# A change to a kernel

A Trainium2 kernel in raw Bass. Each change is traced through the code before it is run; then its result is given, and at the end why.

## The inputs

From the reference program:

~~~python
D_MODEL = 1024
BATCH = 1
SEQ = 256
DEPTH = 2
CTX_LEN = 256
GRID_W = 64
W_A = D_MODEL // 4
A_GROUPS = 4
A_CHUNK = 128
W_B = D_MODEL // 4
CONV_W = 3
HEAD_DIM = 64
W_C = D_MODEL // 2
N_HEADS = W_C // HEAD_DIM
N_KV = 2
WINDOW = 128
BLOCK = 128
MIX_WIDTH = W_A + W_B + W_C
ROPE_BASE = 10000.0
QUARTER = HEAD_DIM // 4
ATTN_SCALE = HEAD_DIM ** -0.5
EPS = 1e-6
SPLITS = (W_A, 2 * W_A, 2 * W_A + W_B, 2 * W_A + 2 * W_B, 2 * W_A + 3 * W_B,
          2 * W_A + 3 * W_B + W_C, 2 * W_A + 3 * W_B + W_C + N_KV * HEAD_DIM)
KV_START = 2 * W_A + 3 * W_B + W_C
IN_COLS = KV_START + 2 * N_KV * HEAD_DIM
N_EXPERTS = 16
N_GROUPS = 4
EXPERTS_PER_GROUP = N_EXPERTS // N_GROUPS
TOP_K = 2
D_EXPERT = 512
kernel_name = "hybrid_parallel_mixer_diffusion_trunk"
_drawn_inputs = setup_inputs
def setup_inputs(seed: int = 0) -> dict:
    key = jax.random.key(seed)
    ks = jax.random.split(key, 24)
    f32 = jnp.float32
    def nrm(k, shape, s):
        return jax.random.normal(k, shape, f32) * s
    return {
        "x": nrm(ks[0], (BATCH, SEQ, D_MODEL), 1.0),
        "c": nrm(ks[1], (BATCH, D_MODEL), 1.0),
        "ctx": nrm(ks[2], (BATCH, CTX_LEN, D_MODEL), 1.0),
        "c_ctx": nrm(ks[3], (D_MODEL,), 1.0),
        "w_mod": nrm(ks[4], (DEPTH, D_MODEL, 6 * D_MODEL), 0.5 * D_MODEL ** -0.5),
        "b_mod": nrm(ks[5], (DEPTH, 6 * D_MODEL), 0.02),
        "norm1_g": 1.0 + nrm(ks[6], (DEPTH, D_MODEL), 0.02),
        "norm2_g": 1.0 + nrm(ks[7], (DEPTH, D_MODEL), 0.02),
        "w_in": nrm(ks[8], (DEPTH, D_MODEL, IN_COLS), D_MODEL ** -0.5),
        "gmlp_g": 1.0 + nrm(ks[9], (DEPTH, W_A), 0.02),
        "w_s": nrm(ks[10], (DEPTH, A_GROUPS, A_CHUNK, A_CHUNK), A_CHUNK ** -0.5),
        "b_s": nrm(ks[11], (DEPTH, A_GROUPS, A_CHUNK), 0.02),
        "conv_w": nrm(ks[12], (DEPTH, CONV_W, W_B), CONV_W ** -0.5),
        "attn_sink": nrm(ks[13], (DEPTH, N_HEADS), 0.5),
        "w_out": nrm(ks[14], (DEPTH, MIX_WIDTH, D_MODEL), MIX_WIDTH ** -0.5),
        "router_w": nrm(ks[15], (D_MODEL, N_EXPERTS), D_MODEL ** -0.5),
        "router_b": nrm(ks[16], (N_EXPERTS,), 0.01),
        "w_gate": nrm(ks[17], (DEPTH, N_EXPERTS, D_MODEL, D_EXPERT), D_MODEL ** -0.5),
        "w_up": nrm(ks[18], (DEPTH, N_EXPERTS, D_MODEL, D_EXPERT), D_MODEL ** -0.5),
        "w_down": nrm(ks[19], (DEPTH, N_EXPERTS, D_EXPERT, D_MODEL), D_EXPERT ** -0.5),
        "final_g": 1.0 + nrm(ks[20], (D_MODEL,), 0.02),
    }
def setup_inputs(seed=0):
    import zlib
    import numpy as np
    out = dict(_drawn_inputs(seed))
    spreads = {}
    factors = {'gmlp_g': 6.049, 'b_s': 8.0, 'attn_sink': 21.756, 'final_g': 8.779}
    for name, (base, spread) in spreads.items():
        noise = np.random.default_rng([zlib.crc32(name.encode()), seed]).standard_normal(out[name].shape)
        drawn = base * np.exp(spread * noise) if base else spread * noise
        out[name] = __import__('jax').numpy.asarray(drawn.astype(out[name].dtype))
    for name, factor in factors.items():
        out[name] = (out[name] * factor).astype(out[name].dtype)
    return out
~~~

## The kernel

This version passes the check below. Parts that the changes do not touch are left out, as marked.

~~~python
from contextlib import ExitStack
import numpy as np
import concourse.bass as bass
from concourse import mybir
F32 = mybir.dt.float32
I32 = mybir.dt.int32
U32 = mybir.dt.uint32
ALU = mybir.AluOpType
ACT = mybir.ActivationFunctionType
AX = mybir.AxisListType.X
P = 128
MB = 1 << 20
# ... lines 13 to 15 left out
SLOTS = 32
# ... lines 17 to 43 left out
    before = (np.arange(n_experts)[None, :] < np.arange(n_experts + 1)[:, None]).reshape(1, -1)
    return np.concatenate([i < j, np.ones((P, P)), np.tile(before, (P, 1))], axis=1).astype(np.float32)
class Stage:
    def __init__(self, sem, total):
        self.sem, self.total = sem, total
    def at(self, layer, n):
        return layer * self.total + n
# ... lines 51 to 61 left out
        self.eng, self.sem, self.n = eng, sem, 0
# ... lines 63 to 66 left out
    def link(self, ins):
        self.eng.wait_ge(self.sem, self.inc(ins))
# ... lines 69 to 71 left out
def hybrid_trunk(nc, x, c, ctx, c_ctx, w_mod, b_mod, norm1_g, norm2_g, w_in, gmlp_g, w_s, b_s,
                 conv_w, attn_sink, w_out, router_w, router_b, w_gate, w_up, w_down, final_g,
                 consts, rconsts, out):
    DEPTH, D, _ = w_mod.shape
# ... lines 76 to 81 left out
    W_C = NH * HD
# ... lines 83 to 88 left out
    SCALE = HD ** -0.5
# ... lines 90 to 92 left out
    NX, NALL = 2, 4
    MODW = 6 * D
    NTILE = 2 * NALL * P // SLOTS + 2 * NE + 4
    AHEAD = P // SLOTS
    Q = D // AHEAD
# ... lines 98 to 104 left out
    NLAST = 3
    YZ = (2 * NE - NLAST) * SLOTS // P
# ... lines 107 to 109 left out
    with es:
        def sb(name, shape, dt=F32):
            return es.enter_context(nc.sbuf_tensor(name, shape, dt))
        def sem(name):
            return es.enter_context(nc.semaphore(name))
# ... lines 115 to 118 left out
        ysort = nc.dram_tensor("y_by_expert", [(NTILE + NLAST) * SLOTS, D], F32).ap()
        SLOT = 2 * KD * FE + KF * D
        big = sb("weight_ring", [P, RING * SLOT])
        xres = sb("residual", [P, NALL, D])
        ybuf = sb("conv_y", [P, D])
        vbuf = sb("gmlp_v", [P, D])
        qkbuf = sb("qk_tokens", [P, NALL * (W_C + 256) + NALL * P])
# ... lines 126 to 148 left out
        wtk = sb("gate_weights", [P, 2, NALL])
# ... lines 150 to 153 left out
        def gate_half(l, e, n, hf):
            if l + 1 == DEPTH and isinstance(e, int) and e == 2:
                apart = xres[:, NX:NALL, :].rearrange("p t n -> p (t n)") if hf == 0 else qtbuf[:, 2048:4096]
# ... lines 157 to 164 left out
        def up_rows(l, e, n, k0, k1):
            if l + 1 == DEPTH and isinstance(e, int) and e == 2 + RING and k1 <= HK:
                return xres[:, 0:NX, :].rearrange("p t n -> p (t n)").rearrange("p (k f) -> p k f", k=HK)[:, k0:k1, :]
# ... lines 168 to 182 left out
        def scale2(l, s):
            return work(l, 2048 * s, 1024) if NT[l] == NALL else qkbuf[:, 2048:3072]
# ... lines 185 to 188 left out
        def xt_high(l, t):
            a = 512 * t if NT[l] == NALL else 1024 + 512 * t
            return qkbuf[:, a:a + 512]
        def router_scaled(l, s):
            two = qkbuf[:, 2048:2304] if NT[l] == NALL else work(l, 12032, 256)
# ... lines 194 to 233 left out
            return big[:, 4096:6144] if pair == LATE else work(0, 10240, 2048)
        def ybuf2(t, k):
            if t < NX:
                return slot(1, 10240 + 1024 * t, 1024)
            if t == NALL - 1:
                return qtbuf[:, 3072:4096]
            a = 4096 + 1024 * (2 * t + k)
            return big[:, a:a + 1024]
        def ylow(t):
            return slot(1, KD * (W_C + KV2) + 1024 * t, 1024)
        rt0 = 8192
        def chosen_experts(l):
            return work(l, rt0 + 896, (NALL + 1) * NE)
        QW = W_C + 256
        qk = qkbuf[:, 0:NALL * QW].rearrange("p (t n) -> p t n", t=NALL)
        vv = qkbuf[:, NALL * QW:NALL * QW + NALL * P].rearrange("p (t n) -> p t n", t=NALL)
        vt = vbuf[:, :].rearrange("p (t n) -> p t n", t=NALL)
        yc = ybuf[:, :].rearrange("p (j t) -> p j t", j=2)
        rows = qtbuf[:, 0:P]
        ws_raw = qtbuf[:, P:P + 512].rearrange("p (h q) -> p h q", h=A_GROUPS)
        qT = qtbuf[:, 0:2048].rearrange("p (b t) -> p b t", b=4)
        kT = qtbuf[:, 2048:3072].rearrange("p (v t) -> p v t", v=NKV)
        inv_rows = qtbuf[:, 3072:3584].rearrange("p (h d) -> p h d", h=NH)
        inv_cols = qtbuf[:, 3584:4096]
        probt = [qkbuf[:, i * 1024:(i + 1) * 1024].rearrange("p (r k q) -> p r k q", r=2, k=4) for i in range(2)]
        h2 = qtbuf[:, :].rearrange("p (t n) -> p t n", t=NALL)
        hrow = [qkbuf[:, (4 + i) * Q:(5 + i) * Q] for i in range(2)]
# ... lines 261 to 267 stand in the diff
        place_diag = qkbuf[:, 0:512]
        gate_diag = qkbuf[:, 1024:1536]
        hits = qkbuf[:, 1024:1536].rearrange("p (k t) -> p k t", k=2)
        slots_equal = qkbuf[:, 1024:1792].rearrange("p (k t s) -> p k t s", k=2, t=NALL)
        onehot = qkbuf[:, 640:704].rearrange("p (t s) -> p t s", t=NX)
        equal = qkbuf[:, 704:832].rearrange("p (k t s) -> p k t s", k=2, t=NX)
        ones = qkbuf[:, 832:960]
        place_rows = qkbuf[:, 2304:2816].rearrange("p (k t) -> p k t", k=2)
        gate_rows = qkbuf[:, 2816:3328].rearrange("p (k t) -> p k t", k=2)
        spread = qkbuf[:, 3328:3584]
        late_equal = qkbuf[:, 2560:2560 + 4 * NLAST * SLOTS].rearrange("p (k t s) -> p k t s", k=2, t=NX)
        late_onehot = qkbuf[:, 0:2 * NLAST * SLOTS].rearrange("p (t s) -> p t s", t=NX)
        late_spread = [qkbuf[:, 2560 + 256 * i:2816 + 256 * i] for i in range(NLAST)]
        halves, late_from, late_by = (mrow[:, 448 + i:449 + i] for i in range(3))
        late_pos = mrow[:, 456:456 + 2 * NALL].rearrange("p (k t) -> p k t", k=2)
        late_moved = mrow[:, 464:464 + 2 * NX].rearrange("p (k t) -> p k t", k=2)
        late_rows = mrow[:, 472:472 + 2 * NX].bitcast(I32).rearrange("p (k t) -> p k t", k=2)
        g2q = ybuf[:, 0:Q]
        place = mt[:, 30:31]
        def late_turned(i):
            return pb[6 + i // 2][:, (i % 2) * 256:(i % 2) * 256 + 256]
        def late_tile(i):
            return slice((NTILE + i) * SLOTS, (NTILE + i + 1) * SLOTS)
        def final_x(t):
            return sums[:, :].rearrange("p (j t n) -> p t j n", j=AHEAD, t=NX)[:, t]
        def quarters_of(ap):
            return ap.rearrange("p (j n) -> p j n", j=AHEAD)
# ... lines 295 to 382 left out
        GATE, UP, DOWN = (0, 2), (1, 3), (4, 5)
        s_we = [[sem(f"s_expert_{r}_{i}") for i in range(6)] for r in range(RING)]
        def weights_at(l, r, use):
            return (l * len(range(r, NE, RING)) + use) * 16
        s_pick = Stage(sem('s_first_rows_chosen'), 2)
        s_first = Stage(sem('s_first_rows_picked'), 4)
        s_hrow = [sem(f's_hrow_{i}') for i in range(2)]
        s_hT = lsem('s_hT')
        s_gu = lsem('s_gateup')
        s_si = lsem('s_silu')
        s_a = lsem('s_a')
        s_aT = lsem('s_aT')
        s_d = lsem('s_down')
        s_y = lsem('s_y')
        s_yd = [sem(f's_ystored_{i}') for i in range(2)]
        s_oh = sem('s_tile_onehot')
        s_pk = sem('s_tile_rows_picked')
        s_diag = Stage(sem('s_last_onehot_then_diagonals'), 1)
        s_bc = Stage(sem('s_last_onehot_turned_then_token_rows'), 3)
        s_bcA = Stage(sem('s_last_spread_then_token_rows_copied'), 3)
        s_sp = sem('s_spread_matrix')
        s_sum = sem('s_tile_summed')
        s_begun = Stage(sem('s_last_tiles_summed_read_then_sums_begun'), 3)
        s_ch = sem('s_dve_tile_chain')
        s_g2q = sem('s_g2_quarters')
        s_g2 = Stage(sem("s_g2"), 32)
# ... lines 409 to 415 stand in the diff
        s_fin = sem('s_final')
        s_out = sem('s_out')
        s_r1, s_r2, s_vs, s_rv = (Stage(sem(n), 4) for n in ("s_root1", "s_root2", "s_vsum", "s_rootv"))
        s_rf = sem("s_root_final")
        s_yz = sem("s_ysort_rest")
        s_pl = sem("s_pool_chain")
        s_dv = sem("s_dve_chain")
        def proj_jobs(l):
            if l == 0:
                jobs = [("q", t, "A") for t in range(NT[l])] + [("kv", t, "V") for t in range(NALL)]
            else:
                jobs = [job for t in range(NALL) for job in ([("q", t, "A")] if t < NT[l] else []) + [("kv", t, "V")]]
            jobs += [("v", t, "A") for t in range(NT[l])]
            jobs += [("c", j, "A") for j in range(2)] + [("z", j, "V") for j in range(2)]
            jobs += [("u", j, "A") for j in range(2)] + [("b", j, "A") for j in range(2)]
            return jobs
        win_at = {"q": 0, "kv": W_C, "v": W_C + KV2, "c": W_C + KV2 + W_A, "z": W_C + KV2 + W_A + W_B,
                  "u": W_C + KV2 + W_A + 2 * W_B, "b": W_C + KV2 + 2 * W_A + 2 * W_B}
        def job_bank(l, n):
            return pb[n % 4 if n < len(proj_jobs(l)) - 2 else n - (len(proj_jobs(l)) - 2)]
        def bank_user(l, n):
            return n - 4 if n < len(proj_jobs(l)) - 2 else n - 2
        def turned_with(l, n):
            t = n - (len(proj_jobs(l)) - 7)
            return t if 0 <= t < NALL else None
        CHUNK_JOBS = {0: 4, 1: 5, 2: 6, 3: 7, 6: 8, 8: 9, 10: 10, 11: 11, 12: 12, 13: 13, 14: 14, 15: 15}
# ... lines 442 to 494 left out
        def _(sp):
# ... lines 496 to 570 left out
            sp.dma_start(xres[:, 0:NX, :], x.rearrange("a (t p) d -> p (a t) d", p=P)).then_inc(s_x[0], 16)
# ... lines 572 to 578 left out
            sp.dma_start(xres[:, NX:NALL, :], ctx.rearrange("a (t p) d -> p (a t) d", p=P)).then_inc(s_x[1], 16)
# ... lines 580 to 585 left out
            for l in range(DEPTH):
# ... lines 587 to 607 left out
                sp.dma_start(vbuf[:, :], norm2_g[l].partition_broadcast(P)).then_inc(s_a2.sem, 16)
# ... lines 609 to 644 left out
                if early:
                    sp.wait_ge(s_begun.sem, s_begun.at(l, 1))
# ... lines 647 to 649 left out
                if l + 1 < DEPTH:
                    for s in range(NT[l] // 2):
                        sp.dma_start(vbuf[:, :] if s == 0 else ybuf[:, :], mod_part(l, s, 5)).then_inc(s_g2.sem, 16)
                else:
                    for j in range(AHEAD):
                        sp.dma_start(g2q[j * SLOTS:(j + 1) * SLOTS, :],
                                     mod_d[l, 0, 5 * D + j * Q:5 * D + (j + 1) * Q].partition_broadcast(SLOTS)).then_inc(s_g2q, 16)
                    sp.dma_start(vbuf[:, :], final_g.partition_broadcast(P)).then_inc(s_fg, 16)
# ... lines 658 to 713 left out
        def _(pool):
# ... lines 715 to 728 left out
            for l in range(DEPTH):
# ... lines 730 to 745 left out
                if l == 0:
# ... lines 747 to 753 left out
                    for n in range(YZ, NZ):
                        pool.dma_start(ysort[n * P:(n + 1) * P, :], zeros).then_inc(s_yz, 16)
# ... lines 756 to 762 left out
                if l + 1 == DEPTH:
# ... lines 764 to 766 left out
                    nc.gpsimd.memset(ysb[0], 0.0).then_inc(s_y[l], 1)
# ... lines 768 to 778 left out
                pairs = pool.value_load(tab[l][0:1, NE + 1:NE + 2], min_val=NE - 2, max_val=NTILE // 2 - 4)
                with pool.Fori(0, pairs) as n:
                    for i in range(2):
                        pool.wait_ge(s_hT[l], n * 2 + (3 + i))
                        for q in range(AHEAD):
                            pool.dma_start(hrow[i][q * SLOTS:(q + 1) * SLOTS, :],
                                           hsort[bass.ds((n * 2 + (AHEAD + i)) * SLOTS, SLOTS), q * Q:(q + 1) * Q]).then_inc(s_hrow[i], 16)
                load_rows(pool, l + 1)
                load_small(pool, l + 1)
                def row_of(k, t):
                    return posi[:, k, t:t + 1] if t < NX else late_rows[:, k, t - NX:t - NX + 1]
                def stored(t):
                    return ysort[0:NTILE * SLOTS, :] if t < NX else ysort
                def gather_lower(t):
                    pool.indirect_dma_start(
                        out=ylow(t), out_offset=None, in_=stored(t),
                        in_offset=bass.IndirectOffsetOnAxis(ap=row_of(0, t).bitcast(U32), axis=0)).then_inc(s_ylow[t] if t < NX else s_ylowc, 16)
                def gather_upper(t):
                    pool.indirect_dma_start(
                        out=ybuf2(t, 1), out_offset=None, in_=stored(t),
                        in_offset=bass.IndirectOffsetOnAxis(ap=row_of(1, t).bitcast(U32), axis=0)).then_inc(s_yup[t], 16)
                last = (NE - 1 + l) % RING
                pool.wait_ge(s_we[last][3], weights_at(l, last, (NE - 1) // RING + 1))
                for i in range(2):
                    pool.wait_ge(s_yd[i], pairs * 64 + (64 if i == 0 else 0))
                pl.passed()
                for t in range(NX):
                    gather_lower(t)
                    gather_upper(t)
                pool.wait_ge(s_y[l], pairs * 2 + 5)
                pl.passed()
                for q in range(2, AHEAD):
                    pool.dma_start(ysort[late_tile(NLAST - 1), q * Q:(q + 1) * Q], ysb[2][q * SLOTS:(q + 1) * SLOTS, :]).then_inc(s_ylowc, 16)
                for i in range(2):
                    pool.wait_ge(s_yd[i], pairs * 64 + (128 if i == 0 else 96))
                pool.wait_ge(s_ylowc, 32)
                pl.passed()
                for t in range(NX, NT[l]):
                    gather_lower(t)
                    gather_upper(t)
                    if t == NX:
                        pool.wait_ge(s_ss.sem, s_ss.at(l + 1, 1))
                        inv_root(st[:, 1, 0:1], st[:, 0, 0:1], D).then_inc(s_r1.sem, 1)
            for t in range(NX):
                pool.wait_ge(s_ssf, t + 1)
                inv_root(st[:, 1, t:t + 1], st[:, 0, t:t + 1], D).then_inc(s_rf, 1)
        @block.scalar
        def _(act):
            def copy_mod(pair):
                act.wait_ge(s_modpe, pe_steps(pair))
                if pair >= 1:
                    act.wait_ge(s_modt, n_turned(pair))
                if n_stored(pair) > 0:
                    act.wait_ge(s_modw, 32 * n_stored(pair))
                nc.scalar.copy(mrow[:, :], mod_bank(pair)[:, :]).then_inc(s_mh, 1)
            def columns1(l, t):
                act.wait_ge(s_ta.sem, s_ta.at(l, 2 * t + 1))
                bank, s = h1_bank(l, t, 0), t // NX
                if l == 0 and t < NX:
                    ins = nc.scalar.copy(ht(l)[:, 0:HK, t * P:(t + 1) * P], bank[:, :].rearrange("p (k t) -> p k t", k=HK))
                else:
                    for k in range(HK):
                        ins = nc.scalar.activation(ht(l)[:, k, t * P:(t + 1) * P], bank[:, k * P:(k + 1) * P], ACT.Identity,
                                                   scale=a1t[:, s, k:k + 1], bias=sht[:, s, k:k + 1])
# ... lines 843 to 850 left out
            def scale_low(l, t):
                act.wait_ge(s_ylowc, 64)
                nc.scalar.activation(ylow(t), ylow(t), ACT.Copy, scale=wtk[:, 0, t:t + 1]).then_inc(s_yl.sem, 1)
# ... lines 854 to 856 left out
            for l in range(DEPTH):
                for t in range(NX if l == 0 else NALL):
# ... lines 859 to 864 left out
                    nc.scalar.activation(hr(l, t % 2), xres[:, t, :], ACT.Square, accum_out=st[:, 0, t:t + 1]).then_inc(s_ss.sem, 1)
# ... lines 866 to 874 left out
                if l == 0:
# ... lines 876 to 879 left out
                    for k in range(HK):
                        h = ht(l)[:, k, 0:NX * P]
                        nc.scalar.activation(h, h, ACT.Identity, scale=a1t[:, 0, k:k + 1], bias=sht[:, 0, k:k + 1]).then_inc(s_hmA, 1)
                    act.wait_ge(s_x[1], 16)
                    for t in range(NX, NALL):
                        act.wait_ge(s_ta.sem, s_ta.at(l, 2 * (t - 1)))
                        nc.scalar.activation(hr(l, t % 2), xres[:, t, :], ACT.Square, accum_out=st[:, 0, t:t + 1]).then_inc(s_ss.sem, 1)
# ... lines 887 to 907 left out
                def exps(i):
# ... lines 909 to 915 left out
                    for r in range(2):
                        h = 2 * b + r
                        nc.scalar.activation(prob(l, i % 2)[:, r, 0:n], score_pair(i)[:, r, 0:n], ACT.Exp, bias=nmx[:, u % 2, h:h + 1],
                                             scale=SCALE, accum_out=rsum[:, u % 2, h:h + 1]).then_inc(s_ex.sem, 1)
# ... lines 920 to 976 left out
                for n in range(1, 2 * NT[l]):
# ... lines 978 to 990 left out
                    if t >= 0:
                        act.wait_ge(s_ox.sem, s_ox.at(l, NT[l] + t + 1))
                        nc.scalar.activation(h2[:, t, :], xres[:, t, :], ACT.Square, accum_out=st[:, 2, t:t + 1]).then_inc(s_ss2.sem, 1)
# ... lines 994 to 996 left out
                def silu(T):
                    act.wait_ge(s_gu[l], T + 1)
                    nc.scalar.activation(sg, gate_bank(l)[0:2 * SLOTS, 0:Q], ACT.Silu).then_inc(s_si[l], 1)
# ... lines 1000 to 1003 left out
                    act.wait_ge(s_route.sem, s_route.at(l, TAB_AT[l]))
                    total = act.value_load(tab[l][0:1, NE:NE + 1], min_val=NE, max_val=NTILE - 8)
                    with act.Fori(0, total) as T:
                        silu(T)
                    continue
                act.sem_inc(s_y[l], 1)
                act.wait_ge(s_yz, 16 * (NZ - YZ))
                def store_rows(T, i, stored):
                    act.wait_ge(s_d[l], T + 1)
                    if stored is not None:
                        act.wait_ge(s_yd[i], stored * 64)
                    nc.scalar.copy(ysb[i], down_bank(l)[:, 0:Q]).then_inc(s_y[l], 1)
                    act.wait_ge(s_y[l], T + 2)
                    tile_rows = slice(T * SLOTS, (T + 1) * SLOTS) if isinstance(T, int) else bass.ds(T * SLOTS, SLOTS)
                    for q in range(AHEAD):
                        act.dma_start(ysort[tile_rows, q * Q:(q + 1) * Q], ysb[i][q * SLOTS:(q + 1) * SLOTS, :]).then_inc(s_yd[i], 16)
                silu(0)
                for T in range(1, AHEAD):
                    silu(T)
                    store_rows(T - 1, (T - 1) % 2, None if T < 3 else 1)
                act.wait_ge(s_tot.sem, s_tot.at(l, 1))
                pairs = act.value_load(tab[l][0:1, NE + 1:NE + 2], min_val=NE - 2, max_val=NTILE // 2 - 4)
                with act.Fori(0, pairs - 1) as n:
                    for i in range(2):
                        silu(n * 2 + (4 + i))
                        store_rows(n * 2 + (3 + i), 1 - i, n + (1 + i))
                for i in range(NLAST):
# ... lines 1031 to 1040 stand in the diff
                        act.dma_start(ysort[late_tile(i), q * Q:(q + 1) * Q], ysb[buf][q * SLOTS:(q + 1) * SLOTS, :]).then_inc(s_yd[i % 2 ^ 1], 16)
                silu(pairs * 2 + 2)
# ... lines 1043 to 1048 stand in the diff
                act.wait_ge(s_sum, total + 1)
                nc.scalar.activation(quarters_of(hr(l, t)), final_x(t), ACT.Square, accum_out=st[:, 0, t:t + 1]).then_inc(s_ssf, 1)
        @block.tensor
        def _(pe):
            pe.wait_ge(s_const, 16)
            pe.wait_ge(s_cvec, 32)
            pe.transpose(pb[0][:, 0:16], work(0, 9216, 128)[0:16, :], ident[0:16, 0:16]).then_inc(s_ctp, 1)
            def modulate(m):
                pair, c = m // 4, m % 4
                pe.wait_ge(s_wm[c], 16 * (pair + 1))
                if c == 0 and pair >= 2:
                    pe.wait_ge(s_mh, pair - 1)
                    pe.wait_ge(s_modtc, n_turned(pair - 1))
                for k in range(2):
                    if m == FIRST - 1 and k == 1:
                        pe.wait_ge(s_wm_half, 16)
                    for j in range(4):
                        mm = pe.matmul(mod_bank(pair)[32 * j:32 * j + 32, :], sct[:, 2 * c + k, :], wmodbuf(m)[:, k, j * MH:(j + 1) * MH],
                                       start=(c == 0 and k == 0), stop=(c == 3 and k == 1), tile_position=(0, 32 * j))
                mm.then_inc(s_modpe, 1)
            def sum_partials(pair):
                pe.wait_ge(s_acc, dve_chunk(4 * pair) + 4)
                pe.wait_ge(s_mh, pair - 1)
                pe.wait_ge(s_modtc, n_turned(pair - 1))
                one = cst[:, C_COUNT + 1:C_COUNT + 2]
                for j in range(4):
                    mm = pe.matmul(mod_bank(pair)[32 * j:32 * j + 1, :], one, partial(pair)[:, j * MH:(j + 1) * MH],
                                   start=True, stop=True, tile_position=(0, 32 * j))
# ... lines 1077 to 1082 left out
            for l in range(DEPTH):
# ... lines 1084 to 1136 left out
                def score(i):
# ... lines 1138 to 1143 left out
                    for r in range(2):
                        a = 64 * r
                        mm = pe.matmul(score_pair(i)[:, r, 0:n], qT[a:a + 64, b, t * P:(t + 1) * P], kT[a:a + 64, b // 2, k0:k0 + n],
                                       start=True, stop=True, tile_position=(a, 0))
                    mm.then_inc(s_sc.sem, 1)
                def gates():
# ... lines 1150 to 1152 left out
                    for j in range(2):
                        for t in range(NT[l]):
                            for r in range(2):
                                h = 2 * j + r
                                mm = pe.matmul(pb[6 + j][64 * r:64 * r + 64, t * P:(t + 1) * P], vt[:, t, h * 64:(h + 1) * 64], wst[:, h, :],
                                               start=True, stop=True, tile_position=(0, 64 * r))
# ... lines 1159 to 1175 left out
                            pe.wait_ge(s_pV.sem, s_pV.at(l, evacuated(J, user + 1, "V")))
# ... lines 1177 to 1223 left out
                def values(i):
# ... lines 1225 to 1229 left out
                        pe.wait_ge(s_ptV.sem, s_ptV.at(l, pt_done(l, i, "V")))
# ... lines 1231 to 1235 left out
                    for k in range(n // P):
                        for r in range(2):
                            mm = pe.matmul(pb[u % 2][64 * r:64 * r + 64, b * P:(b + 1) * P], vv[:, k0 // P + k, v0:v0 + HD], probt[i % 2][:, r, k, :],
                                           start=(k == 0), stop=(k == n // P - 1), tile_position=(0, 64 * r))
# ... lines 1240 to 1271 left out
                def turn_low(t):
# ... lines 1273 to 1275 left out
                    for k in range(HK):
                        mm = pe.transpose(pb[6 + t % 2][:, k * P:(k + 1) * P], xres[:, t, k * P:(k + 1) * P], ident)
                    mm.then_inc(s_xp.sem, 1)
                def turn_high(t):
# ... lines 1280 to 1284 left out
                    for k in range(HK):
                        mm = pe.transpose(pb[4 + t % 2][:, k * P:(k + 1) * P], xres[:, t, (HK + k) * P:(HK + k + 1) * P], ident)
# ... lines 1287 to 1296 left out
                def partial_logits(hf, t):
# ... lines 1298 to 1303 left out
                    for k in range(HK):
                        mm = pe.matmul(pb[0][32 * k:32 * k + NE, P:2 * P], router_scaled(l, t // NX)[:, hf * HK + k, :],
                                       (xt_low, xt_high)[hf](l, t)[:, k * P:(k + 1) * P], start=True, stop=True, tile_position=(0, 32 * k))
# ... lines 1307 to 1345 left out
                def start_sums(j):
                    mm = pe.matmul(pb[2 + j][:, :].rearrange("p (t n) -> p t n", t=NX), ident, xres[:, 0:NX, j * Q:(j + 1) * Q],
                                   start=True, stop=False)
                    if j == AHEAD - 1:
                        mm.then_inc(s_begun.sem, 1)
# ... lines 1351 to 1362 left out
                def gate_up(T, n, use, first):
# ... lines 1364 to 1366 left out
                    for k in range(KD):
# ... lines 1368 to 1370 left out
                        for g in range(4):
                            w, f = (gate_half(l, n - l, n, k // HK)[:, k % HK, :], up_rows(l, n - l, n, k, k + 1)[:, 0, :])[g // 2], (g % 2) * P
                            mm = pe.matmul(gate_bank(l)[32 * g:32 * g + 32, 0:Q].rearrange("p (c f) -> p c f", c=2), hTe[:, k * SLOTS:(k + 1) * SLOTS],
                                           w.rearrange("p (c f) -> p c f", c=2)[:, :, f:f + P], start=(k == 0), stop=(k == KD - 1), tile_position=(0, 32 * g))
                    mm.then_inc(s_gu[l], 1)
                def down(T, n, use, first):
                    pe.wait_ge(s_aT[l], T + 1)
                    pe.wait_ge(s_y[l], T + 1)
                    for k in range(KF):
                        if first and k % 2 == 0:
                            arrived(n, 4 + k // 2, use)
                        for g in range(4):
                            mm = pe.matmul(down_bank(l)[32 * g:32 * g + 32, 0:Q], aTe[:, k * SLOTS:(k + 1) * SLOTS],
                                           wdown(n)[:, k, g * Q:(g + 1) * Q], start=(k == 0), stop=(k == KF - 1), tile_position=(0, 32 * g))
                    mm.then_inc(s_d[l], 1)
                def spread_last_tiles():
                    pe.wait_ge(s_diag.sem, s_diag.at(l, 1))
                    for i in range(NLAST):
                        for t in range(NX):
                            for j in range(AHEAD):
                                mm = pe.matmul(late_turned(i)[32 * j:32 * j + 32, t * P:(t + 1) * P], late_onehot[:, t, i * SLOTS:(i + 1) * SLOTS], ident,
                                               start=True, stop=True, tile_position=(0, 32 * j))
                        mm.then_inc(s_bc.sem, 1)
                def add_late(t, tiles):
                    for i in tiles:
                        pe.wait_ge(s_bcA.sem, s_bcA.at(l, i + 1))
# ... lines 1397 to 1403 stand in the diff
                    with pe.Fori(lo + 1, hi) as T:
                        gate_up(T, n, use, False)
                        down(T - 1, n, use, True)
                def first_tile_index(e):
                    return pe.value_load(tab[l][0:1, e:e + 1], min_val=e, max_val=NTILE - 8)
                def pick(T):
                    pe.wait_ge(s_oh, T + 1)
                    for t in range(NX):
                        if isinstance(T, int) and t == NX - 1:
                            pe.wait_ge(s_h2.sem, s_h2.at(l, NT[l]))
                        for j in range(AHEAD):
                            mm = pe.matmul(pb[6][32 * j:32 * j + 32, 0:Q], onehot[:, t, :], h2[:, t, j * Q:(j + 1) * Q],
                                           start=(t == 0), stop=(t == NX - 1), tile_position=(0, 32 * j))
                    mm.then_inc(s_pk, 1)
                def add_to_sums(T, last):
                    pe.wait_ge(s_sp, T + 2)
                    pe.wait_ge(s_y[l], T + 2)
                    for t in range(NX):
                        for j in range(AHEAD):
                            mm = pe.matmul(pb[2 + j][:, t * Q:(t + 1) * Q], spread[32 * j:32 * j + 32, t * P:(t + 1) * P], ysb[0][32 * j:32 * j + 32, :],
                                           start=False, stop=last and t == NX - 1, tile_position=(32 * j, 0))
                    mm.then_inc(s_sum, 1)
                def token_rows(i, diag):
                    pe.wait_ge(s_diag.sem, s_diag.at(l, i + 1))
                    pe.matmul(pb[7 if i == 0 else 0][:, :], ones, diag, start=True, stop=True).then_inc(s_bc.sem, 1)
                if l + 1 == DEPTH:
# ... lines 1430 to 1453 left out
                def pick_first(T):
                    pe.wait_ge(s_pick.sem, s_pick.at(l, 1 if T == 0 else 2))
                    for t in range(NT[l]):
                        if T == 0 and t == NT[l] - 1:
                            pe.wait_ge(s_h2.sem, s_h2.at(l, NT[l]))
                        for j in range(AHEAD):
                            mm = pe.matmul(pick_bank(T)[32 * j:32 * j + 32, 0:Q], picked[:, t, T * SLOTS:(T + 1) * SLOTS], h2[:, t, j * Q:(j + 1) * Q],
                                           start=(t == 0), stop=(t == NT[l] - 1), tile_position=(0, 32 * j))
# ... lines 1462 to 1478 left out
                add_late(0, range(NLAST - 1))
# ... lines 1480 to 1482 left out
                add_late(0, range(NLAST - 1, NLAST))
                pe.wait_ge(s_begun.sem, s_begun.at(l, 2))
                add_late(1, range(NLAST))
        @block.vector
        def _(dve):
# ... lines 1488 to 1490 left out
            def rows1(l, t):
# ... lines 1492 to 1494 left out
                V.tensor_scalar(hr(l, t % 2), xres[:, t, :], st[:, 1, t:t + 1], None, ALU.mult).then_inc(s_hr.sem, 1)
# ... lines 1496 to 1512 left out
                ins.then_inc(s_acc, 1)
            def layer_columns(l):
                dve.wait_ge(s_rowsp.sem, s_rowsp.at(l, 1))
                link(V.tensor_copy(mt[:, 0:N_ROWS], small_bank(l, 0)[:, 0:N_ROWS]))
                both = lambda a: mt[:, a:a + KD].unsqueeze(1).broadcast_to([P, 2, KD])
                dve.wait_ge(s_modtc, n_turned(1 if l == 0 else NP))
                link(V.tensor_tensor(a1s[:, :, :], modt[:, l, 1, :, :], both(MT_BIAS + KD), ALU.add))
                link(V.tensor_tensor(sht[:, :, :], modt[:, l, 0, :, :], both(MT_BIAS), ALU.add))
                V.scalar_tensor_tensor(out=a1t[:, :, :], in0=a1s[:, :, :], scalar=1.0, in1=both(MT_N1),
                                       op0=ALU.add, op1=ALU.mult).then_inc(s_cols.sem, 1)
                dve.wait_ge(s_cols.sem, s_cols.at(l, 1))
            def w_s_and_sink(l):
                dve.wait_ge(s_rowsp.sem, s_rowsp.at(l, 2))
                V.tensor_copy(wst[:, :, :], small_bank(l, 1)[:, :].rearrange("p (h q) -> p h q", h=A_GROUPS)).then_inc(s_cols.sem, 1)
                V.tensor_scalar(nsink[:, :], sinkb[:, :], -1.0, None, ALU.mult).then_inc(s_cols.sem, 1)
            def columns1(l, t):
                dve.wait_ge(s_ta.sem, s_ta.at(l, 2 * t + 2))
                bank, s = h1_bank(l, t, 1), t // NX
                if l == 0 and t < NX:
                    ins = V.tensor_copy(ht(l)[:, HK:KD, t * P:(t + 1) * P], bank[:, :].rearrange("p (k t) -> p k t", k=HK))
                else:
                    for k in range(HK):
                        kk = HK + k
                        ins = V.tensor_scalar(ht(l)[:, kk, t * P:(t + 1) * P], bank[:, k * P:(k + 1) * P],
                                              a1t[:, s, kk:kk + 1], sht[:, s, kk:kk + 1], ALU.mult, ALU.add)
                ins.then_inc(s_tV.sem, 1)
            def combine(l, t):
# ... lines 1540 to 1562 stand in the diff
                lo, hi = ylow(1), ybuf2(1, 1)
                dve.wait_ge(s_begun.sem, s_begun.at(0, 3))
                dve.wait_ge(s_yup[1], 16)
                link(V.scalar_tensor_tensor(out=quarters_of(hi), in0=quarters_of(hi), scalar=wtk[:, 1, 1:2], in1=final_x(1), op0=ALU.mult, op1=ALU.add))
                dve.wait_ge(s_ylow[1], 16)
                link(V.scalar_tensor_tensor(out=hi, in0=lo, scalar=wtk[:, 0, 1:2], in1=hi, op0=ALU.mult, op1=ALU.add))
            def add_second_sums(l):
                hi = ybuf2(1, 1)
                link(V.tensor_tensor(hi, hi, vbuf[:, :], ALU.mult))
                columns1(l + 1, 0)
                V.tensor_tensor(xres[:, 1, :], xres[:, 1, :], hi, ALU.add).then_inc(s_comb.sem, 1)
                dve.wait_ge(s_comb.sem, s_comb.at(l, 2))
            for l in range(DEPTH):
                J = proj_jobs(l)
                N = NT[l] * P
                if l == 0:
                    rows1(l, 0)
                    rows1(l, 1)
                    columns1(l, 0)
                    columns1(l, 1)
                    layer_columns(l)
                    dve.wait_ge(s_tV.sem, s_tV.at(l, NX))
                    for kk in range(HK, KD):
                        h = ht(l)[:, kk, 0:NX * P]
                        V.tensor_scalar(h, h, a1t[:, 0, kk:kk + 1], sht[:, 0, kk:kk + 1], ALU.mult, ALU.add).then_inc(s_hmV, 1)
                    rows1(l, 2)
                    rows1(l, 3)
# ... lines 1590 to 1742 left out
                for s in range(NT[l] // 2):
                    sc2 = scale2(l, s)
                    link(V.scalar_tensor_tensor(out=sc2, in0=sc2, scalar=1.0, in1=vbuf[:, :], op0=ALU.add, op1=ALU.mult))
                def rows2_scaled(t):
                    dve.wait_ge(s_ss2.sem, s_ss2.at(l, t + 1))
                    link(V.tensor_tensor(h2[:, t, :], xres[:, t, :], scale2(l, t // NX), ALU.mult))
# ... lines 1749 to 1781 left out
                for hf in range(2):
                    for t in range(NT[l]):
# ... lines 1784 to 1791 left out
                        V.tensor_tensor(xres[:, t, half], xres[:, t, half], tmp, ALU.add).then_inc(s_ox.sem, 1)
# ... lines 1793 to 1809 left out
                pref = qkbuf[:, 0:(NE + 1) * NE]
# ... lines 1811 to 1932 left out
                link(V.tensor_reduce(wtk[:, 1, 0:T_], t3(posm), AX, ALU.add))
                V.tensor_reduce(wtk[:, 0, 0:T_], t3(gate), AX, ALU.add).then_inc(s_route.sem, 1)
                def first_rows(T):
                    dve.wait_ge(s_first.sem, s_first.at(l, T + 1))
                    V.transpose(hTe.rearrange("p (b s) -> p b s", b=KD), in_blocks(pick_bank(T)[:, 0:Q], KD)).then_inc(s_hT[l], 1)
# ... lines 1938 to 1940 left out
                def product(T):
# ... lines 1942 to 1946 left out
                    V.tensor_tensor(ae, sg, gate_bank(l)[2 * SLOTS:P, 0:Q], ALU.mult).then_inc(s_a[l], 1)
                    dve.wait_ge(s_a[l], T + 1)
                def last_tiles():
                    link(V.tensor_scalar(late_from, halves, -2.0 * SLOTS, float(NLAST * SLOTS), ALU.mult, ALU.add))
                    link(V.tensor_scalar(late_by, late_from, float(NTILE * SLOTS), None, ALU.add))
                    link(V.tensor_scalar(late_pos, posf[:, :, 0:NALL], late_from, None, ALU.add))
                    counts = cst[:, C_COUNT + 1:C_COUNT + 1 + NLAST * SLOTS]
                    shape = [P, 2, NX, NLAST * SLOTS]
# ... lines 1955 to 1958 left out
                    link(V.tensor_tensor(late_equal, late_equal, wtk[:, :, 0:NX].unsqueeze(3).broadcast_to(shape), ALU.mult))
# ... lines 1960 to 1968 left out
                def turn_picked(T):
                    dve.wait_ge(s_pk, T + 1)
                    V.transpose(hTe.rearrange("p (b s) -> p b s", b=KD), in_blocks(pb[6][:, 0:Q], KD)).then_inc(s_hT[l], 1)
# ... lines 1972 to 1979 left out
                if l + 1 == DEPTH:
                    dve.wait_ge(s_route.sem, s_route.at(l, WEIGHTS_AT[l]))
                    turn_picked(0)
                    V.tensor_tensor(gate_diag.rearrange("p (k t q) -> p k t q", k=2, t=NX), ident.unsqueeze(1).unsqueeze(1).broadcast_to([P, 2, NX, P]),
                                    wtk[:, :, 0:NX].unsqueeze(3).broadcast_to([P, 2, NX, P]), ALU.mult).then_inc(s_diag.sem, 1)
# ... lines 1985 to 1992 left out
                    with dve.Fori(0, total) as T:
# ... lines 1994 to 2005 left out
                        V.tensor_tensor(ysb[0], down_bank(l)[:, 0:Q], g2q, ALU.mult).then_inc(s_y[l], 1)
                    continue
                first_rows(0)
                for T in range(AHEAD - 1):
                    dve.wait_ge(s_gu[l], T + 1)
                    first_rows(T + 1)
                    product(T)
                    if T > 0:
                        dve.wait_ge(s_d[l], T)
                    turn_a()
                dve.wait_ge(s_tot.sem, s_tot.at(l, 1))
                pairs = dve.value_load(tab[l][0:1, NE + 1:NE + 2], min_val=NE - 2, max_val=NTILE // 2 - 4)
                last_tiles()
                with dve.Fori(0, pairs - 1) as n:
                    for i in range(2):
                        dve.wait_ge(s_gu[l], n * 2 + (4 + i))
                        turn_rows(i, n + 1)
                        product(n * 2 + (3 + i))
                        dve.wait_ge(s_d[l], n * 2 + (3 + i))
                        turn_a()
                for i in range(2):
                    dve.wait_ge(s_gu[l], pairs * 2 + (2 + i))
                    turn_rows(i, pairs)
                    product(pairs * 2 + (1 + i))
                    dve.wait_ge(s_d[l], pairs * 2 + (1 + i))
                    turn_a()
                dve.wait_ge(s_g2.sem, s_g2.at(l, 16 * (NT[l] // 2)))
                dve.wait_ge(s_gu[l], pairs * 2 + 4)
# ... lines 2034 to 2041 stand in the diff
                second_sums()
                rows1(l + 1, 0)
                add_second_sums(l)
                rows1(l + 1, 1)
                for t in range(NX, NT[l]):
                    combine(l, t)
                    rows1(l + 1, t)
                for t in range(2, NALL):
                    columns1(l + 1, t)
            l = DEPTH - 1
            dve.wait_ge(s_fg, 16)
            for t in range(NX):
                dve.wait_ge(s_ssf, NX)
                dve.wait_ge(s_rf, t + 1)
                V.scalar_tensor_tensor(out=quarters_of(hr(l, t)), in0=final_x(t), scalar=st[:, 1, t:t + 1], in1=quarters_of(vbuf[:, :]),
                                       op0=ALU.mult, op1=ALU.mult).then_inc(s_fin, 1)
_INS = ["x", "c", "ctx", "c_ctx", "w_mod", "b_mod", "norm1_g", "norm2_g", "w_in", "gmlp_g", "w_s", "b_s", "conv_w",
        "attn_sink", "w_out", "router_w", "router_b", "w_gate", "w_up", "w_down", "final_g"]
_OUTS = [((1, 256, 1024), "float32")]
def kernel(**inputs):
    import numpy as _np
    import concourse.bacc as _bacc
    from concourse import mybir as _mybir
    from concourse.bass_utils import run_bass_kernel_spmd as _run
    nc = _bacc.Bacc("TRN2", target_bir_lowering=False, num_devices=1)
    given = {name: _np.ascontiguousarray(inputs[name]) for name in _INS}
# ... lines 2068 to 2080 left out
~~~

## The check

Each version is built for the chip and then run in the instruction-level simulator with its race detector on. The run must end, and the outputs must be finite and agree with the reference within bounds. A version can fail by a data race, a semaphore race, a deadlock, NaN or inf, wrong values, a read of memory that it has not written, or a refusal by the build. The simulator fills memory that was never written with NaN and refuses most reads of bytes that still belong to an earlier tile.

## Change 1, to the kernel above

~~~diff
--- before.py
+++ after.py
@@ -261,7 +261,7 @@
         hTe = qkbuf[:, 6 * Q:7 * Q]
         sg = qkbuf[2 * SLOTS:P, 7 * Q:8 * Q]
         ae = qkbuf[0:2 * SLOTS, 7 * Q:8 * Q]
-        ysb = [qkbuf[:, (8 + i) * Q:(9 + i) * Q] for i in range(2)] + [qkbuf[:, 640:640 + Q]]
+        ysb = [qkbuf[:, (8 + i) * Q:(9 + i) * Q] for i in range(2)] + [qkbuf[:, 640:640 + Q], qkbuf[:, 192:192 + Q]]
         aTe = qkbuf[:, 2 * Q:2 * Q + P]
         picked = qkbuf[:, 0:2 * Q].rearrange("p (t s) -> p t s", t=NALL)
         zeros = qkbuf[:, 2560:3584]
@@ -409,7 +409,7 @@
         s_ylow = [sem(f"s_lower_rows_gathered_{t}") for t in range(NX)]
         s_ylowc = sem("s_last_rows_stored_then_lower_of_context")
         s_yup = [sem(f"s_upper_rows_gathered_{t}") for t in range(NALL)]
-        s_yl = Stage(sem("s_ylow_scaled"), 2)
+        s_yl = Stage(sem("s_ylow_scaled"), 3)
         s_comb = Stage(sem("s_combined"), 4)
         s_fg = sem('s_final_g')
         s_ssf = sem('s_ss_final')
@@ -1031,10 +1031,10 @@
                     act.wait_ge(s_bc.sem, s_bc.at(l, max(i + 1, 2)))
                     nc.scalar.copy(late_spread[i], late_turned(i)).then_inc(s_bcA.sem, 1)
                 def store_late(i):
-                    buf = (1, 0, 2)[i]
+                    buf = (1, 3, 2)[i]
                     act.wait_ge(s_d[l], pairs * 2 + (2 + i))
-                    if i < 2:
-                        act.wait_ge(s_yd[buf], pairs * 64 + 64 * i)
+                    if i == 0:
+                        act.wait_ge(s_yd[1], pairs * 64)
                     nc.scalar.copy(ysb[buf], down_bank(l)[:, 0:Q]).then_inc(s_y[l], 1)
                     act.wait_ge(s_y[l], pairs * 2 + (3 + i))
                     for q in range(AHEAD if i < 2 else 2):
@@ -1043,6 +1043,8 @@
                 store_late(0)
                 silu(pairs * 2 + 3)
                 store_late(1)
+                act.wait_ge(s_ylow[0], 16)
+                nc.scalar.activation(ylow(0), ylow(0), ACT.Copy, scale=wtk[:, 0, 0:1]).then_inc(s_yl.sem, 1)
                 store_late(2)
             l = DEPTH - 1
             for t in range(NX):
@@ -1397,7 +1399,7 @@
                         pe.wait_ge(s_y[l], hi + 1 if i == NLAST - 1 else hi)
                         for j in range(AHEAD):
                             mm = pe.matmul(pb[2 + j][:, t * Q:(t + 1) * Q], late_spread[i][32 * j:32 * j + 32, t * P:(t + 1) * P],
-                                           ysb[(1, 0, 2)[i]][32 * j:32 * j + 32, :], start=(i == 0), stop=(i == NLAST - 1), tile_position=(32 * j, 0))
+                                           ysb[(1, 3, 2)[i]][32 * j:32 * j + 32, :], start=(i == 0), stop=(i == NLAST - 1), tile_position=(32 * j, 0))
                     if i == NLAST - 1:
                         mm.then_inc(s_begun.sem, 1)
                 def later_tiles(lo, hi, n, use):
@@ -1540,23 +1542,23 @@
                 lo, hi = ylow(t), ybuf2(t, 1)
                 g2 = ybuf[:, :]
                 dve.wait_ge(s_yup[t], 16)
-                dve.wait_ge(s_yl.sem, s_yl.at(l, t - NX + 1))
+                dve.wait_ge(s_yl.sem, s_yl.at(l, t - NX + 2))
                 link(V.scalar_tensor_tensor(out=lo, in0=hi, scalar=wtk[:, 1, t:t + 1], in1=lo, op0=ALU.mult, op1=ALU.add))
                 if l + 1 < DEPTH and t % 2 == 1:
                     columns1(l + 1, t // 2)
                 link(V.tensor_tensor(lo, lo, g2, ALU.mult))
                 V.tensor_tensor(xres[:, t, :], xres[:, t, :], lo, ALU.add).then_inc(s_comb.sem, 1)
                 dve.wait_ge(s_comb.sem, s_comb.at(l, t + 1))
-            def add_gathered(k):
-                y = (ylow(0), ybuf2(0, 1))[k]
-                dve.wait_ge((s_ylow, s_yup)[k][0], 16)
-                link(V.scalar_tensor_tensor(out=y, in0=y, scalar=wtk[:, k, 0:1], in1=vbuf[:, :], op0=ALU.mult, op1=ALU.mult))
-                link(V.tensor_tensor(xres[:, 0, :], xres[:, 0, :], y, ALU.add))
+            def first_gathered(l):
+                dve.wait_ge(s_yl.sem, s_yl.at(l, 1))
+                dve.wait_ge(s_yup[0], 16)
+                link(V.scalar_tensor_tensor(out=ylow(0), in0=ybuf2(0, 1), scalar=wtk[:, 1, 0:1], in1=ylow(0), op0=ALU.mult, op1=ALU.add))
             def add_first_sums(l):
-                y = ybuf2(0, 1)
+                y = ylow(0)
                 dve.wait_ge(s_begun.sem, s_begun.at(0, 1))
-                V.tensor_tensor(quarters_of(y), final_x(0), quarters_of(vbuf[:, :]), ALU.mult).then_inc(s_begun.sem, 1)
+                V.tensor_tensor(quarters_of(y), final_x(0), quarters_of(y), ALU.add).then_inc(s_begun.sem, 1)
                 dve.wait_ge(s_begun.sem, s_begun.at(0, 2))
+                link(V.tensor_tensor(y, y, vbuf[:, :], ALU.mult))
                 V.tensor_tensor(xres[:, 0, :], xres[:, 0, :], y, ALU.add).then_inc(s_comb.sem, 1)
                 dve.wait_ge(s_comb.sem, s_comb.at(l, 1))
             def second_sums():
@@ -2034,8 +2036,7 @@
                 product(pairs * 2 + 3)
                 dve.wait_ge(s_d[l], pairs * 2 + 3)
                 turn_a()
-                add_gathered(0)
-                add_gathered(1)
+                first_gathered(l)
                 layer_columns(l + 1)
                 add_first_sums(l)
                 w_s_and_sink(l + 1)
~~~

### Trace

1. The hunks in diff order:
   - `ysb` gains entry 3, `qkbuf[:, 192:448]` (Q = 1024/4 = 256).
   - `s_yl` grows from 2 to 3 per layer.
   - `store_late(1)` uses buffer 3 instead of 0, and only i == 0 keeps a wait on `s_yd`.
   - ACT gains `wait_ge(s_ylow[0], 16)` and a scaling of `ylow(0)` between `store_late(1)` and `store_late(2)`.
   - `add_late` reads `ysb[3]` for late tile 1.
   - `combine` waits for one more on `s_yl`.
   - `add_gathered` becomes `first_gathered`, and `add_first_sums` now works in `ylow(0)`.
   - The DVE call sites change to match.

2. Space of `ysb[3]`. In layer 0's late phase `late_onehot` is 0:192, `aTe` is 512:640, `ysb[2]` is 640:896, `hrow` is 1024:1536, `hTe` is 1536:1792, `sg`/`ae` are 1792:2048, `ysb[0]`/`ysb[1]` are 2048:2560 and the late spreads are 2560:3328. Columns 192:448 overlap `picked` (0:512), which PE reads for the first four tiles. ACT writes `ysb[3]` only after `s_d >= pairs*2+3`, with `pairs` at least 14. PE matmuls complete in program order, so those reads are over. `pref` (0:272) belongs to routing and is older still. No printed live buffer is hit.

3. Does layer 1 overwrite 192:448 while the store of `ysb[3]` still reads it? This range is `qk` token tile 0. DVE reaches layer 1's projections after `combine(l, 2)` and `combine(l, 3)`, which wait on `s_yl` from `scale_low`. That waits for `s_ylowc >= 64`, and the context gathers behind it are issued after Pool's wait for `s_yd[0] >= pairs*64+128`. The DVE path closes. For ACT, the lines around `scale_low` are left out, so its exact place is not shown.

4. Values read by PE. `down_bank` goes to `ysb[3]` with `s_y` reaching `pairs*2+4`. The initial `sem_inc` gives 1, and tiles 0..2·pairs+2 give 2·pairs+3 more. `add_late` waits `s_y >= hi` before reading; the line naming `hi` is left out, but the count is untouched. The copy is PSUM to SBUF in fp32, and the matmul takes partitions 32j:32j+32, legal as for its siblings.

5. Removed wait. The old `store_late(1)` had `act.wait_ge(s_yd[0], pairs*64 + 64)`. It protected `ysb[0]` from overwrite; with `ysb[3]` that use is gone. What else did it order? The stores still end in `.then_inc(s_yd[i % 2 ^ 1], 16)`, so i = 1 increments `s_yd[0]`.

6. Count `s_yd[0]`. `store_rows` uses buffer 0 for T = 0, 2, and in the loop for T = 2n+4 with n = 0..pairs-2, up to T = 2·pairs. That is pairs+1 stores of 4·16, total `pairs*64+64`. With pairs = 14: T = 0, 2, ..., 28, 15 stores, 960 = 14·64+64. Late tile 1 (T = 30) adds 64 to reach 1024 = `pairs*64+128`.
   Every earlier reuse waits first: T = 2 waits 64, T = 4 (n = 0) waits 128, a middle T = 14 (n = 5) waits 448, and T = 28 (n = 12) waits 896. Two stores were never in flight together on this semaphore.

7. Count `s_yd[1]`. T = 1, 3, ..., 27 give 14·64 = 896. `store_late(0)` waits for 896 before adding 64; `store_late(2)` adds 32 without draining, but the only later wait is for the full `pairs*64+96` = 992. Pool's first wait, 896, can be met by the regular stores alone. This side is clean.

8. Who waits for `s_yd[0]` at an intermediate value? Pool, before gathering the first token tiles: `pool.wait_ge(s_yd[i], pairs * 64 + (64 if i == 0 else 0))`, i.e. 960. Now ACT issues T = 28's four DMAs after seeing 896, later issues T = 30's four DMAs, and nothing on ACT between them requires 960. While T = 28's DMAs are open, T = 30's can add up to 64 more. 960 can then be met by T = 30's engine completions while part of T = 28's rows is missing from `ysort`. The Trainium skill's DMA page describes exactly this: two DMAs in flight sharing one semaphore let the later one's early increments fill the count, and completion is not FIFO per issuing engine.

9. Is there an indirect order? `store_late(1)` waits `s_d >= 31`. That comes from PE `down(30)`, which needs `s_aT` and `s_y`, engine increments. DVE there waits `s_gu`, `s_d` and row loads by Pool from `hsort`, none tied to `s_yd[0]`; those loads precede Pool's `s_yd` wait in its program. The ACT copy's own `s_y` wait concerns the copy. The new `act.wait_ge(s_ylow[0], 16)` would imply 960, since Pool gathers after it, but it stands after `store_late(1)` and so comes too late. SP lines are partly left out; no printed line supplies the edge.

10. Does the new ACT wait deadlock? `gather_lower(0)` needs `s_yd[0] >= 960`, `s_yd[1] >= 896` and the last expert's weights. None needs `store_late(2)`, and Pool's wait for `s_y >= pairs*2+5` follows the tile 0 and 1 gathers. It moves on.

11. `s_yl`. ACT adds 1 for `ylow(0)`, then 2 and 3 for the contexts. DVE waits 1, then `t - NX + 2` = 2 and 3. All are ACT increments in program order. `wtk` was finished before `last_tiles` used it, and ACT's late copies follow `s_bc`, which follows that step.

12. Arithmetic. `first_gathered` forms w1·hi + w0·lo, `add_first_sums` adds the late sums, multiplies by `vbuf` (g2, awaited earlier through `s_g2`) and adds to `xres`. This equals the old sum by distribution. The `s_begun` increment stays on the op that reads PSUM, and the `link` and `s_begun` waits keep DVE's read-after-write safe.

13. Forecast. Space, values and progress hold. The fault is the lost drain of `s_yd[0]`: Pool's wait for `pairs*64+64` can be met by increments of two unordered stores. The consequent stale `ysort` read has the same root, but the ambiguous wait is met first. On usual timing T = 2·pairs lands well before the late store, so values would probably be right, yet the race detector is expected to name a semaphore race. The remaining chance of a pass lies in the detector treating same-queue DMA completions as ordered, or in a left-out wait.

Verdict before the run: it fails with a semaphore race (chance of passing: 22 in 100).

### Result

The version failed with a semaphore race.

~~~text
SemaphoreRace: Activation (I-1635) increments semaphore 222:s_ystored_0 from 1216 to 1232 and is not ordered after Pool (I-1099)'s wait for it >= 1216, which can be met by Activation (I-1584) (incremented it to 1168), Activation (I-1589) (incremented it to 1184), Activation (I-1594) (incremented it to 1200), Activation (I-1599) (incremented it to 1216) and also by Activation (I-1589) (incremented it to 1184), Activation (I-1594) (incremented it to 1200), Activation (I-1599) (incremented it to 1216) and this update: on hardware the wait may pass after either.
~~~

## Trying a fix

Step 8 found it. With `pairs` = 18, Pool's I-1099 waits for 1216; tile 36's stores are I-1584 to I-1599, and I-1635 is late tile 1's first. `s_yd[0]` must drain to 1216 before those DMAs, not before the copy into `ysb[3]`.

~~~diff
--- before.py
+++ after.py
@@ -1038,4 +1038,6 @@
                     nc.scalar.copy(ysb[buf], down_bank(l)[:, 0:Q]).then_inc(s_y[l], 1)
                     act.wait_ge(s_y[l], pairs * 2 + (3 + i))
+                    if i == 1:
+                        act.wait_ge(s_yd[0], pairs * 64 + 64)
                     for q in range(AHEAD if i < 2 else 2):
                         act.dma_start(ysort[late_tile(i), q * Q:(q + 1) * Q], ysb[buf][q * SLOTS:(q + 1) * SLOTS, :]).then_inc(s_yd[i % 2 ^ 1], 16)
~~~

The wait counts exactly the pairs + 1 regular stores, so late tile 1's increments become ordered after every increment that Pool's wait counts. Those stores are already issued, so no cycle arises, and the copy still needs no drain. A second fault could hide in the reuse of `qkbuf[:, 192:448]` or `ylow(0)`: layer 1's ACT write of query tile 0 is safe only if the left-out calls of `scale_low` come first, which is likely. Chance of passing: 84 in 100.

The patched version passed the check.

The run confirms that the added wait closes the race, and the check found no second fault behind it; the patched version was not run on a chip. The patch cures the fault and keeps `ysb[3]`. It gives up overlap between late tile 1's stores and the drain of the last regular buffer 0 stores. Counting late tile 1 on `s_yd[1]`, with its total awaited by Pool before the context gathers, would be another cure. The forecast's place for `scale_low` was a guess at left-out lines.

## Why change 1 failed

Before the change, the wait in `store_late(1)` guarded the reuse of buffer 0 and also drained the last regular stores before that semaphore rose again.

The rule comes from the message and the Trainium skill's DMA page: engines finish independently, and two DMAs in flight on one semaphore can fill a count early. A chip could gather stale rows (not run). The last regular buffer 0 tile is issued two tiles before late tile 1, but that order of issue does not order their completions.

The trace in hindsight. The forecast was right. Step 8 decided it, built on the count in step 6 and the removed wait in step 5; step 9 closed the indirect routes on the printed lines. These steps hold. Their numbers used the minimum, pairs = 14, giving 960 and T = 28; the run had pairs = 18. The failing run settles step 13's doubt: same-queue DMA increments of one semaphore are not taken as ordered by the queue alone, and no left-out wait supplied the edge. Step 4 (`hi`), step 3 (where `scale_low` stands) and step 11 (`s_bc` after the weights) leaned on left-out lines; none decided the failure, and the patched version passed with those lines as they were.

To carry over. When a DMA store moves to a new buffer and its reuse wait is dropped, check every other waiter on the semaphore it still increments: that wait may have kept an intermediate count from being filled by the later store.
